# A change to a kernel

A Trainium2 kernel in raw Bass. Each change is traced through the code before it is run; then its result is given, and at the end why.

## The inputs

From the reference program:

~~~python
D_MODEL = 1024
BATCH = 1
SEQ = 512
DEPTH = 1
MEM_LEN = 256
POOL_WINDOWS = (2, 4, 8, 16)
POOL_GROUPS = 4
POOL_GROUP_DIM = D_MODEL // 8
POOL_DIM = POOL_GROUPS * POOL_GROUP_DIM
MLA_HEADS = 8
QK_NOPE_DIM = 128
QK_ROPE_DIM = 64
V_HEAD_DIM = 128
Q_LORA_RANK = 384
KV_LORA_RANK = 256
MLA_V_DIM = MLA_HEADS * V_HEAD_DIM
ROPE_THETA = 10000.0
Q_BLOCK = 128
XATTN_HEADS = 4
XATTN_HEAD_DIM = 128
XATTN_DIM = XATTN_HEADS * XATTN_HEAD_DIM
N_BRANCHES = 3
IN_SPLIT_SIZES = (POOL_DIM, Q_LORA_RANK, KV_LORA_RANK, QK_ROPE_DIM, XATTN_DIM, N_BRANCHES * D_MODEL)
D_IN = sum(IN_SPLIT_SIZES)
N_GROUPS = 4
EXPERTS_PER_GROUP = 8
N_EXPERTS = N_GROUPS * EXPERTS_PER_GROUP
TOP_K = 2
D_EXPERT = D_MODEL // 4
MOE_BLOCK = 128
RMS_EPS = 1e-6
NEG_INF = -1e30
DEPTH_2 = 2
HEAD_DIM = 64
A_Q_HEADS = 8
A_KV_HEADS = 2
WINDOW = 128
B_HEADS = 8
WIN_ROWS = 8
WIN_COLS = 16
QCOLS = 16
KCOLS = QCOLS + WIN_COLS
C_Q_HEADS = 8
C_KV_HEADS = 2
A_Q = A_Q_HEADS * HEAD_DIM
BRANCH_WIDTH = A_Q
def setup_inputs(seed=0):
    out = dict(first_inputs(seed))
    for name, value in second_inputs(seed + 1).items():
        if name != "x":
            out[name + "_2"] = value
    return out
def setup_inputs(seed=0):
    import zlib
    import numpy as np
    out = dict(_drawn_inputs(seed))
    spreads = {}
    factors = {'gate_b': 3.481,
     'q_norm_g': 3.494,
     'mem_norm_g': 3.924,
     'b_router_group': 5.914,
     'b_router_expert': 4.364,
     'ffn1_norm_2': 4.73,
     'mix_norm_2': 8.0,
     'sink_a_2': 8.0,
     'rpb_b_2': 6.037,
     'qnorm_c_2': 8.0,
     'knorm_c_2': 8.0,
     'ffn2_norm_2': 4.974,
     'final_norm_2': 2.728}
    for name, (base, spread) in spreads.items():
        noise = np.random.default_rng([zlib.crc32(name.encode()), seed]).standard_normal(out[name].shape)
        drawn = base * np.exp(spread * noise) if base else spread * noise
        out[name] = __import__('jax').numpy.asarray(drawn.astype(out[name].dtype))
    for name, factor in factors.items():
        out[name] = (out[name] * factor).astype(out[name].dtype)
    return out
~~~

## The kernel

This version passes the check below. Parts that the changes do not touch are left out, as marked.

~~~python
import math
from contextlib import ExitStack, contextmanager
import numpy as np
import concourse.bass as bass
from concourse import mybir
F32 = mybir.dt.float32
F32R = mybir.dt.float32r
I32 = mybir.dt.int32
ALU = mybir.AluOpType
ACT = mybir.ActivationFunctionType
AX = mybir.AxisListType
P = 128
# ... lines 13 to 41 left out
ACC_T, ACC_O = 2, 3
# ... lines 43 to 45 left out
for _name, _n in (("ident", P), ("ones", P), ("pairs", P), ("rot64", P), ("rot32", P),
# ... lines 47 to 65 left out
class Tally:
# ... lines 67 to 89 left out
    def loop(self, eng, times, first=0, **per):
        per = {(("acc", int(k[3:])) if k.startswith("acc") else k): v for k, v in per.items()}
        assert per["panel"] % 2 == 0, "a loop's body takes panels from both slots alike"
        before = dict(self.n)
        self.turn = first
        with eng.Fori(0, times) as i:
# ... lines 96 to 101 left out
        for k, did in did_all.items():
            if did:
                self.n[k] = before.get(k, 0) + did * times
# ... lines 105 to 158 left out
def build(nc, mem, x, meta, positions, tables, g1, g2, tab, w8, w11, wexp, y, rows_in, rows_out):
# ... lines 160 to 164 left out
    with ctx:
# ... lines 166 to 211 left out
        ps = ctx.enter_context(nc.psum_tensor("ps", [P, 2 * N_ACC, BANK], F32))
        def table(name):
            return const[:, COLUMNS[name][0]:COLUMNS[name][0] + COLUMNS[name][1]]
        ident, ones, pairs = table("ident"), table("ones"), table("pairs")
# ... lines 216 to 279 left out
        e_in = [[sem(f"e_in{i}_{j}") for j in range(2 * PARTS)] for i in range(2)]
# ... lines 281 to 292 left out
        a_turned = sem("a_turned")
        a_ready = sem("a_ready")
# ... lines 295 to 399 left out
                for i in range(4):
                    n = P * (i + 1)
                    tok = slice(P * i, n)
                    steps.append(Step(
                        P, [(qb[:, half, tok], kb[:, half, 0:n], 0), (qb[:, 2 + half, tok], kr[:, 0:n], 0)], 0, n,
                        [P * j for j in range(i + 1)],
                        [(P * i, 0, P, [vb[:, half, j, :] for j in range(i + 1)], True, True)],
                        192 ** -0.5, "mask", masks[:, SEQ - n:SEQ], opens=i == 0, closes=i == 3, to=half))
            return steps
        def mem_steps():
            steps = []
            for hd in range(2):
                for i in range(4):
                    steps.append(Step(
                        P, [(qb[:, hd, P * i:P * (i + 1)], kb[:, hd, 0:MEM], 0)], 0, MEM, [0, P],
                        [(P * i, 0, P, [vb[:, hd, j, :] for j in range(2)], True, True)],
                        128 ** -0.5, opens=i == 0, closes=i == 3, to=hd))
            return steps
        def out_chunk(kind, base, s):
            where = {"mla": base * 2 + s.to, "mem": base * 2 + (MEM_O + s.to)}[kind]
            return slice(None), bass.ds(where, 1), slice(0, SEQ)
        def stretch(tile, at, n=E_COLS):
            dims = tile[:, :, :] if len(tile.shape) == 3 else tile[:, :, :, :]
            flat_ = dims.rearrange("p a b -> p (a b)") if len(tile.shape) == 3 else dims.rearrange("p a b c -> p (a b c)")
            return flat_[:, at:at + n]
        ident_r = stretch(hid_hi, PARTS * W_COLS, P)
        e_w = [[[tile[:, W_COLS * i:W_COLS * (i + 1)] for i in range(PARTS)] for tile in (e_hid_hi, e_hid_lo)],
               [[stretch(merged, 0, W_COLS), stretch(merged, W_COLS, W_COLS), e_h_hi[:, 0:W_COLS]],
                [e_h_lo[:, 0:W_COLS], e_h_lo[:, W_COLS:2 * W_COLS], e_h_hi[:, W_COLS:2 * W_COLS]]]]
        o_w = [e_w_hi[:, 0:W_COLS], e_w_lo[:, 0:W_COLS]]
        x_rows = [stretch(qb, 0), stretch(qb, E_COLS)]
        y_rows = [stretch(kb, 0), stretch(vb, 0)]
        h_rows = x_rows + y_rows
        x_cols = [stretch(aux, 0), p_all[:, 0:E_COLS], s_all[:, 0:E_COLS]]
        picked = [[stretch(merged, E_COLS * i) for i in range(4)], x_rows + x_cols[0:2]]
        indices = flat(cs[:, :, :]).bitcast(I32)
        row_index, weight_index = indices[:, 0:2 * STEPS], indices[:, 2 * STEPS:2 * STEPS + PARTS * OVERFLOW]
        past = p_all[:, 512:512 + 8 * (STEPS + 1)].rearrange("p (a n) -> p a n", a=8)
        in_step = p_all[:, 768:768 + 8 * STEPS].rearrange("p (a n) -> p a n", a=8)
        e_act = [t32[:, i, 0:2 * P] for i in range(2)]
        a_cols = [t32[:, 2, 2 * P * i:2 * P * (i + 1)] for i in range(2)]
        o_act, o_cols = (t32[:, i, 2 * P:4 * P] for i in range(2))
        def place(n):
            return 3 * (n // 2) + 2 * (n % 2)
        def o_place(m):
            return 3 * m + 1
        def out_place(n):
            return place(n) - (n == BASE_STEPS - 1)
        def o_out_place(m):
            return o_place(m) + (m == OVERFLOW // 2 - 1)
        def e_used(n, i):
            return (up_used, 2 * n + i + 1) if i < 2 else (down_used, out_place(n) + 1)
        token_root = s_all[:, 440:444]
        logits_turned = p_all[0:N_GROUPS + EXPERTS, 0:SEQ]
        last_root = qb[:, 3, 0:SEQ]
        joint_sum = qb[:, 2, 0:SEQ]
        joint_gain, joint_weight = s_all[:, 448:448 + DC], sinks[:, 0:DC]
        def last_squares(c):
            return merged[:, c, :] if c else kb[:, 0, :]
        def squares_of(c):
            return s_sb[:, 2 * (c % 2), 0:L]
        block = ctx.enter_context(nc.Block())
        @block.tensor
        def _(pe):
            T = Tally()
            def halves(n):
                return [(0, 0, HALF), (1, HALF, HALF)] if n == L else [(0, 0, n)]
            def panel():
                slot = T.n.get("panel", 0) % 2
                pe.wait_ge(lo_done, T.next("panel") + 2)
                return slot
            def take(b=None):
# ... lines 472 to 477 stand in the diff
                return hi[:, j, at:at + n], lo[:, j, at:at + n]
            def high_then_low(b, n, weights, acts, low):
                last = len(weights) - 1
                for k, ((wh, _), parts) in enumerate(zip(weights, acts)):
                    for i, v in enumerate(parts):
                        for bank, at, m in halves(n):
                            pe.matmul(ps[:, 2 * b + bank, 0:m], wh, v[:, at:at + m], start=(k == 0 and i == 0), stop=False)
                pe.wait_ge(lo_done, low)
                for k, ((_, wl), (ah, _)) in enumerate(zip(weights, acts)):
                    for bank, at, m in halves(n):
                        ins = pe.matmul(ps[:, 2 * b + bank, 0:m], wl, ah[:, at:at + m], start=False, stop=k == last)
                ins.then_inc(acc_full[b], 1)
            def product(b, n, weights, acts, ready=None):
                last = len(weights) - 1
                for k, ((wh, wl), (ah, al)) in enumerate(zip(weights, acts)):
                    if ready is not None:
                        pe.wait_ge(ready[0], ready[1] + k + 1)
                    for i, (u, v) in enumerate(((wh, ah), (wh, al), (wl, ah))):
                        for bank, at, m in halves(n):
                            ins = pe.matmul(ps[:, 2 * b + bank, 0:m], u, v[:, at:at + m],
                                            start=(k == 0 and i == 0), stop=(k == last and i == 2))
                ins.then_inc(acc_full[b], 1)
            def turn_values(vT, tiles, b=None):
                pe.wait_ge(raw_q, T.next("raw"))
                b = take(b)
                for t, (at, _) in enumerate(tiles):
                    ins = pe.transpose(ps[:, 2 * b + t // 4, P * (t % 4):P * (t % 4 + 1)], vT[:, at:at + P], ident)
                ins.then_inc(acc_full[b], 1)
            def h(k, n, at=0):
                return pair(h_hi, h_lo, k, n, at)
            def h_all(n, at=0):
                return [h(k, n, at) for k in range(DC)]
            def norm_sum(n, src=None):
                pe.wait_ge(sums_ready, T.next("sums"))
                b = take()
                src = merged[:, 0, :] if src is None else src
                for bank, at, m in halves(n):
                    ins = pe.matmul(ps[:, 2 * b + bank, 0:m], ones, src[:, at:at + m], start=True, stop=True)
                ins.then_inc(acc_full[b], 1)
            def small(lhs, rhs, n, b=None):
                pe.wait_ge(raw_q, T.next("raw"))
                b = take(b)
                for bank, at, m in halves(n):
                    ins = pe.matmul(ps[:, 2 * b + bank, 0:m], lhs, rhs[:, at:at + m], start=True, stop=True)
                ins.then_inc(acc_full[b], 1)
            def linear(n, acts, ready=None):
                if ready is None:
                    slot = T.n.get("panel", 0) % 2
                    panel_of = T.next("panel")
                    pe.wait_ge(hi_done, panel_of)
                    high_then_low(take(), n, [w(slot, k) for k in range(len(acts))], acts, panel_of + 2)
                    return
                slot = panel()
                product(take(), n, [w(slot, k) for k in range(len(acts))], acts, ready)
            def attention(steps):
                pe.wait_ge(q_ready, T.next("q"))
                def scores(t):
                    s, b = steps[t], take(t % 2)
                    out = acc_flat(b)
                    last_of = {col: i for i, (_, _, col) in enumerate(s.scores)}
                    seen = set()
                    for i, (lhs, rhs, col) in enumerate(s.scores):
                        ins = pe.matmul(out[0:s.M, col:col + rhs.shape[-1]], lhs, rhs,
                                        start=col not in seen, stop=last_of[col] == i)
                        seen.add(col)
                    ins.then_inc(acc_full[b], 1)
                def turn(t):
                    s = steps[t]
                    pe.wait_ge(probs_ready, T.next("probs"))
                    take(ACC_T)
                    out = acc_flat(ACC_T)
                    for m, col in enumerate(s.turns):
                        ins = pe.transpose(out[:, P * m:P * (m + 1)], s_sb[:, t % (AHEAD + 1), col:col + P], ident)
                    ins.then_inc(acc_full[ACC_T], 1)
                def sum_values(t):
                    s = steps[t]
                    pe.wait_ge(acc_free[ACC_T], turned[t] + 1)
                    if s.opens:
                        take(ACC_O)
                    out = acc_flat(ACC_O)
                    for col, row, n, tiles, starts, stops in s.values:
                        for m, v in enumerate(tiles):
                            ins = pe.matmul(out[:, col:col + n], v, pT[:, t % 2, m, row:row + n],
                                            start=starts and m == 0, stop=stops and m == len(tiles) - 1)
                    if s.closes:
                        ins.then_inc(acc_full[ACC_O], 1)
# ... lines 564 to 569 stand in the diff
                    turn(t)
                    turned[t] = T.now(("acc", ACC_T))
                    if t:
                        sum_values(t - 1)
                sum_values(len(steps) - 1)
            def paired_attention(pairs, shape, begun=None):
                scored, turned, exped = T.now("p_max"), T.now("p_turned"), T.now("p_exp")
                copied, inverted = T.now("p_copied"), T.now("p_inverse")
                for b in (0, 1, ACC_T):
                    pe.wait_ge(acc_free[b], T.now(("acc", b)) + 1)
                def scores(t):
                    s = pairs[t]
                    if shape.wide and t:
                        pe.wait_ge(p_max, scored + 2 * t)
                    elif t > 1:
                        pe.wait_ge(p_max, scored + 2 * (t - 1))
                    for k, (keys, col) in enumerate(s.keys):
                        for h in range(2):
                            rhs = keys(h)
                            n = rhs.shape[-1] if len(rhs.shape) == 2 else rhs.shape[-1] * rhs.shape[-2]
                            ins = pe.matmul(scores_of(shape, t, h)[:, col:col + n], s.query(h), rhs,
                                            start=True, stop=True)
                            if k == len(s.keys) - 1:
                                ins.then_inc(p_scores, 1)
                def turn(t, h):
                    s = pairs[t]
                    pe.wait_ge(p_exp, exped + 2 * t + h + 1)
                    if shape.wide and h:
                        pe.wait_ge(p_copied[0], copied + t + 1)
                    elif t:
                        pe.wait_ge(p_copied[1 if shape.wide else h], copied + t)
                    for m, col in enumerate(s.turns):
                        ins = pe.transpose(turned_of(shape, h)[:, P * m:P * (m + 1)],
                                           slot_of(shape, t, h)[:, col:col + P], ident)
                    ins.then_inc(p_turned, 1)
                def values(t):
                    s = pairs[t]
                    for h in range(2):
                        pe.wait_ge(p_copied[h], copied + t + 1)
                    if s.to == "meta":
                        take(ACC_T)
                        result, spread_to = 2 * P, 3 * P
                    else:
                        if s.opens:
                            take(ACC_O)
                        result, spread_to = 2 * ACC_O, 2 * ACC_O + 1
                    last = len(s.tiles) - 1
                    for m, tile in enumerate(s.tiles):
                        for h in range(2):
                            pe.matmul(s.out(h, result), vb_flat[:, P * tile + 64 * h:P * tile + 64 * h + 64],
                                      p_tiles(shape, t, h)[:, P * m:P * m + s.M], start=m == 0, stop=m == last)
                    pe.wait_ge(p_inverse, inverted + t + 1)
                    for h in range(2):
                        ins = pe.matmul(s.out(h, spread_to), inverse_of(t, h).to_broadcast([P, 64]), ident[:, 0:s.M],
                                        start=True, stop=True)
                    if s.closes:
                        ins.then_inc(acc_full[ACC_T if s.to == "meta" else ACC_O], 1)
                scores(0)
                if begun is not None:
                    begun()
                for t in range(len(pairs)):
                    if t + 1 < len(pairs):
                        if begun is not None and pairs[t + 1].late:
                            pe.wait_ge(q_ready, T.now("q") + 1)
                        scores(t + 1)
                    if begun is not None and t == 0:
                        pe.wait_ge(q_ready, T.next("q"))
                    turn(t, 0)
                    if shape.wide and t:
                        values(t - 1)
                    turn(t, 1)
                    if not shape.wide and t:
                        values(t - 1)
                values(len(pairs) - 1)
                for name, per in (("p_max", 2), ("p_turned", 2), ("p_exp", 2), ("p_copied", 1), ("p_inverse", 1)):
                    T.next(name, per * len(pairs))
                T.next("parts", sum(s.closes for s in pairs))
                if begun is not None:
                    T.next("q")
            def merge(n, o_at, deep, written=None, at=0):
                chunks = 2 * BRANCH_CHUNKS if deep else BRANCH_CHUNKS
                acts = [pair(hid_hi, hid_lo, o_at + k, n, at) for k in range(chunks)]
                written = written or (acc_free[ACC_O], T.now(("acc", ACC_O)) + 1)
                with T.loop(pe, 2, **(MERGE8 if deep else MERGE4)):
                    for two in range(2):
                        if deep:
                            for one in range(2):
                                linear(n, h_all(n))
                                pe.wait_ge(*written)
                                linear(n, acts)
                        else:
                            for one in range(2):
                                linear(n, h_all(n, at))
                            pe.wait_ge(*written)
                            slot = panel()
                            for one in range(2):
                                product(take(), n, [w(slot, 4 * one + k) for k in range(4)], acts)
            def out_proj(n):
                ready = (merged_ready, T.now("merged"))
                T.next("merged", DC)
                for d in range(DC):
                    ready = ready if d == 0 else None
                    linear(n, [pair(hid_hi, hid_lo, k, n) for k in range(DC)], ready)
            def normed():
                base = T.now("h")
                T.next("h", DC)
                return (h_ready, base)
            def sum_of(first, n, of, b):
                take(b)
                for c in range(DC):
                    pe.wait_ge(squares, first + c + 1)
                    ins = pe.matmul(ps[:, 2 * b, 0:n], ones, of[:, n * c:n * (c + 1)], start=c == 0, stop=c == DC - 1)
                ins.then_inc(acc_full[b], 1)
            sum_of(0, SEQ, x_squares, 2)
            x_written, mem_parts = (h_ready, 0), (h_ready, DC)
            T.next("h", 2 * DC)
            mn = [(flat(hid_hi[:, 0:4, :])[:, MEM * k:MEM * (k + 1)], flat(hid_lo[:, 0:4, :])[:, MEM * k:MEM * (k + 1)])
                  for k in range(DC)]
            tiles = token_tiles(False)
            for two in range(2):
                T.turn = 0
                linear(SEQ, h_all(SEQ), x_written if two == 0 else None)
# ... lines 692 to 697 stand in the diff
                for hd in range(2):
                    turn_values(t32[:, hd, :], tiles[:2])
                attention(mem_steps())
            mem_written = (acc_free[ACC_O], T.now(("acc", ACC_O)) + 1)
            for c in range(4):
                linear(SEQ, h_all(SEQ))
            norm_sum(SEQ, t32[:, 0, 0:SEQ])
            for c in range(2):
                linear(SEQ, h_all(SEQ))
            norm_sum(SEQ, qb[:, 3, 0:SEQ])
            small(table("rot64"), s_sb[:, 0, 0:SEQ], SEQ)
            merge(SEQ, MEM_O, False, mem_written)
            T.next("h", 5)
            pe.wait_ge(h_ready, T.now("h"))
            cq = [pair(hid_hi, hid_lo, 8 + k, SEQ) for k in range(3)]
            ckv = [pair(hid_hi, hid_lo, 11 + k, SEQ) for k in range(2)]
            with T.loop(pe, MLA_PAIRS, **MLA_LOOP):
                slot = panel()
                product(take(), SEQ, [w(slot, k) for k in range(3)], cq)
                slot = panel()
                for half in range(2):
                    product(take(), SEQ, [w(slot, 3 * half + k) for k in range(3)], cq)
                small(table("rot64"), t32[:, 2, 0:SEQ], SEQ)
                for one in range(2):
                    slot = panel()
                    for half in range(2):
                        product(take(), SEQ, [w(slot, 2 * half + k) for k in range(2)], ckv)
                for half in range(2):
                    turn_values(t32[:, half, :], tiles)
                attention(mla_steps())
            mla_written = (acc_free[ACC_O], T.now(("acc", ACC_O)) + 1)
            for g in range(4):
                linear(SEQ, h_all(SEQ))
            merge(SEQ, 0, True, mla_written)
            T.next("h", 4)
            pe.wait_ge(h_ready, T.now("h"))
            slot = panel()
            for g in range(4):
                b = take()
                product(b, SEQ, [w(slot, g)], [pair(hid_hi, hid_lo, O4 + g, SEQ)])
            T.next("h", 4)
            merge(SEQ, O4, False, (h_ready, T.now("h")))
            out_proj(SEQ)
            ready = normed()
            slot = panel()
            b = take()
            n = N_GROUPS + EXPERTS
            for k in range(DC):
                pe.wait_ge(ready[0], ready[1] + (k + 1))
                wh, wl = w(slot, k, n)
                ah, al = h(k, SEQ)
                for i, (u, v) in enumerate(((wh, ah), (wh, al), (wl, ah))):
                    ins = pe.matmul(ps[0:n, 2 * b, :], u, v, start=(k == 0 and i == 0), stop=(k == DC - 1 and i == 2))
            ins.then_inc(acc_full[b], 1)
            pe.wait_ge(sums_ready, T.next("sums"))
            b_sums = take()
            for u in range(4):
                ins = pe.matmul(ps[:, 2 * b_sums, u:u + 1], merged[:, 0, P * u:P * (u + 1)], ones[:, 0:1], start=True, stop=True)
            ins.then_inc(acc_full[b_sums], 1)
            pe.wait_ge(acc_free[b], T.n[("acc", b)] + 1)
            b = take()
            for t in range(4):
                ins = pe.transpose(ps[:, 2 * b, n * t:n * (t + 1)], logits_turned[:, P * t:P * (t + 1)], ident[0:n, 0:n])
            ins.then_inc(acc_full[b], 1)
            pe.wait_ge(ident_ready, 1)
            for t in range(4):
                take(t)
                for c in range(DC):
                    out = acc_flat(t)[:, P * c:P * (c + 1)]
# ... lines 767 to 782 stand in the diff
            def turn_x(s):
                pe.wait_ge(x_row_in[s % 2], 16 * (s // 2) + 16)
                if s:
                    pe.wait_ge(x_ready, s)
                for c in range(DC):
                    ins = pe.transpose(acc_flat(0)[:, P * c:P * (c + 1)], x_rows[s % 2][:, P * c:P * (c + 1)], ident)
                ins.then_inc(x_turned, 1)
            def up_half(to, i, x_at, weights):
                for k in range(4 * i, 4 * i + 4):
                    cols = slice(BANK * (k % 4), BANK * (k % 4 + 1))
                    for e in range(2):
                        ins = pe.matmul(ps[CAP * e:CAP * (e + 1), to, :], x_at[:, P * k + CAP * e:P * k + CAP * (e + 1)],
                                        weights[e][:, cols], start=k == 0, stop=k == DC - 1)
                return ins
            def down_rows(a_at, weights):
                for f in range(2):
                    for half in range(2):
                        for e in range(2):
                            at = E_COLS * f + BANK * half
                            ins = pe.matmul(ps[CAP * e:CAP * (e + 1), 4 + half, :], a_at[:, P * f + CAP * e:P * f + CAP * (e + 1)],
                                            weights[e][:, at:at + BANK], start=f == 0, stop=f == 1)
                return ins
            def turn_a(of):
                for f in range(2):
                    ins = pe.transpose(ps[:, 6, P * f:P * (f + 1)], of[:, P * f:P * (f + 1)], ident)
                return ins
            def gate_up(n, i):
                if i == 0:
                    pe.wait_ge(x_ready, place(n) + 1)
                    if n > 1:
                        pe.wait_ge(a_done, n - 1)
                for e in range(2):
                    pe.wait_ge(e_in[n % 2][PARTS * e + i], 16 * (n // 2) + 16)
                up_half(2 + n % 2, i, x_cols[n % 2], [e_w[n % 2][e][i] for e in range(2)]).then_inc(up_used, 1)
            def turn(n):
                pe.wait_ge(a_done, n + 1)
                if n % 2:
                    pe.wait_ge(a_ready, n)
                elif n:
                    pe.wait_ge(o_ready, n // 2)
                turn_a(e_act[n % 2]).then_inc(a_turned, 1)
            def down(n):
                pe.wait_ge(a_ready, n + 1)
                if n:
                    pe.wait_ge(y_row, out_place(n))
                for e in range(2):
                    pe.wait_ge(e_in[n % 2][PARTS * e + 2], 16 * (n // 2) + 16)
                down_rows(a_cols[n % 2], [e_w[n % 2][e][2] for e in range(2)]).then_inc(down_used, 1)
            def o_gate_up(m, i):
                if i == 0:
                    pe.wait_ge(x_ready, o_place(m) + 1)
                    if m:
                        pe.wait_ge(o_done, m)
                for e in range(2):
                    pe.wait_ge(o_in[e], 16 * (PARTS * m + i) + 16)
                up_half(7, i, x_cols[2], o_w).then_inc(o_used, 1)
            def o_turn(m):
                pe.wait_ge(o_done, m + 1)
                pe.wait_ge(a_ready, 2 * m + 2)
                turn_a(o_act).then_inc(o_turned, 1)
            def o_down(m):
                pe.wait_ge(o_ready, m + 1)
                pe.wait_ge(y_row, o_out_place(m))
                for e in range(2):
                    pe.wait_ge(o_in[e], 16 * (PARTS * m + 2) + 16)
                down_rows(o_cols, o_w).then_inc(down_used, 1)
            for b in range(N_ACC):
# ... lines 850 to 855 stand in the diff
                gate_up(n, 0)
                if m:
                    o_turn(m - 1)
                gate_up(n, 1)
                turn_x(o_place(m))
                if m:
                    o_down(m - 1)
                turn_x(place(n + 1))
                if m:
# ... lines 865 to 870 stand in the diff
                    turn_x(place(n + 2))
                down(n)
                turn(n + 1)
                o_gate_up(m, 1)
            down(n + 1)
            o_turn(m)
            o_down(m)
# ... lines 878 to 883 stand in the diff
                    if t == 3 and c % 2:
# ... lines 885 to 890 stand in the diff
                pe.matmul(ps[0:P // 2, 2 * b, :], ones[:, 0:P // 2], sq[:, META:L], start=c == 0, stop=c == DC - 1)
                pe.matmul(ps[upper, 2 * b, :], joint_weight[:, c:c + 1].to_broadcast([P, P // 2]), sq[:, META:L],
                          start=c == 0, stop=c == DC - 1)
                ins = pe.matmul(ps[upper, 2 * b + 1, 0:META], ones[:, 0:P // 2], sq[:, 0:META], start=c == 0, stop=c == DC - 1)
            ins.then_inc(acc_full[b], 1)
            pe.wait_ge(joint_ready, 1)
            b = take()
            pe.matmul(ps[:, 2 * b, :], ones, joint_sum, start=True, stop=True).then_inc(acc_full[b], 1)
            def ffn(n=L):
                ready = normed()
                for g in range(GROUPS):
                    T.turn = 0
                    base = T.now("hid")
                    def unit():
                        linear(n, h_all(n))
                        linear(n, h_all(n))
                        T.next("hid")
                    linear(n, h_all(n), ready if g == 0 else None)
                    if g == 0:
                        norm_sum(n)
                    linear(n, h_all(n))
                    T.next("hid")
                    with T.loop(pe, UNITS // 2 - 1, **FFN_IN):
                        unit()
                        unit()
                    unit()
                    unit()
                    def down(ready=None):
                        linear(n, [pair(hid_hi, hid_lo, k, n) for k in range(UNITS)], ready)
                    with T.loop(pe, 3, first=2, **FFN_OUT):
                        down((hid_ready, base))
                        down()
                    down()
                    down()
            def mixer(n, at):
                meta = n == L
                ready = normed()
                tiles = token_tiles(True)
                for kind in "abc":
                    rot = table("rot64")
                    if kind == "b":
                        with T.loop(pe, 2, **(PAIRED_LOOP if meta else CLOSING_LOOP)):
                            for c in range(2):
                                linear(L, h_all(L))
                                linear(n, h_all(n, at))
                                pe.wait_ge(raw_q, T.next("raw"))
                                b = take(0)
                                pe.transpose(ps[:, 2 * b, 0:P], t32[:, 0, 0:P], ident).then_inc(acc_full[b], 1)
                                linear(L, h_all(L))
                                b = take()
                                for m in range(8):
                                    ins = pe.transpose(acc_flat(b)[:, P * m:P * (m + 1)],
                                                       v_blocks[:, P * m:P * (m + 1)], ident)
                                ins.then_inc(acc_full[b], 1)
                                pe.wait_ge(q_ready, T.next("q"))
                                paired_attention(blocked_pairs(meta), BLOCKED_B)
                    else:
                        def head_sums():
                            pe.wait_ge(squares, T.next("squares"))
                            b = take()
                            for bank, at, m in halves(L):
                                ins = pe.matmul(ps[:, 2 * b + bank, 0:m], pairs, squares_of(0)[:, at:at + m],
                                                start=True, stop=True)
                            ins.then_inc(acc_full[b], 1)
                        def query_sums(j):
                            pe.wait_ge(squares, T.next("squares"))
                            b = take()
                            for i in range(4):
                                ins = pe.matmul(ps[:, 2 * b, 2 * i:2 * i + 2],
                                                squares_of(j + 1)[:, META + P * i:META + P * (i + 1)], pairs[:, ::64],
                                                start=True, stop=True)
                            if j == 3 and meta:
                                ins = pe.matmul(ps[0:4 * META, 2 * b, 8:10], meta_squares, pairs[:, ::64],
                                                start=True, stop=True)
                            ins.then_inc(acc_full[b], 1)
                        linear(L, h_all(L), ready if kind == "a" else None)
                        if kind == "a":
                            norm_sum(L)
                        linear(n, h_all(n, at))
                        if kind == "a":
                            linear(n, h_all(n, at))
                        else:
                            head_sums()
                        small(rot_k if kind == "c" else rot, t32[:, 0, :], L)
                        for j in range(4):
                            if j == 3:
                                linear(L, h_all(L))
                            elif kind == "c" or j:
                                linear(n, h_all(n, at))
                            if kind == "c":
                                query_sums(j)
                            small(rot_q if kind == "c" else rot, t32[:, (j + 1) % 3, at:L], n, ACC_O if j == 3 else None)
                        pe.wait_ge(q_ready, T.next("q"))
                        paired_attention(grouped_pairs(kind, meta), GROUPED_A if kind == "a" else GROUPED_C,
                                         lambda: turn_values(aux_flat, tiles, ACC_O))
                    merge(n, O4, False, (parts_ready, T.now("parts")), at)
                out_proj(n)
            pe.wait_ge(const_in, 2 * 16)
            T.next("squares", 3 * DC)
            for layer in range(LAYERS - 1):
                ffn()
                mixer(L, 0)
                ffn()
# ... lines 994 to 999 stand in the diff
            T = Tally()
            def split(m, count, width=PANEL):
                slot = m % 2
                act.wait_ge(raw_in[slot], 16 * count + 16)
                act.activation(w_hi[:, slot, 0:width * P], raw[:, slot, 0:width * P], ACT.Copy).then_inc(hi_done, 1)
            def full(b=None):
                b, k = T.acc(b)
                act.wait_ge(acc_full[b], k)
                return b, k
            def last_of_panel(b=None, then=PANEL):
                b, k = full(b)
                T.next("panel")
                split(T.n["panel"] + 1, T.half("panel", 1), then)
                return b, k
            def root(b, out, n, of):
                act.activation(out, acc(b, n), ACT.Sqrt, bias=table("eps"), scale=1.0 / of).then_inc(acc_free[b], 1)
            def norm(n, n_squares=0, src=None, of=D, to_h=False, to=None):
                if n_squares:
                    act.wait_ge(src_ready, T.next("src"))
                    for c in range(n_squares):
                        act.activation(merged[:, c, 0:n], src(c), ACT.Square).then_inc(squares, 1)
                b, k = full()
                root(b, as_acc(t32[:, 1, 0:n], n) if to is None else to, n, of)
                if to_h:
                    for c in range(DC):
                        act.wait_ge(normed_chunk, T.next("normed"))
                        act.activation(h_hi[:, c, 0:n], t32[:, 2 * (c % 2), 0:n], ACT.Copy).then_inc(normed_hi, 1)
            def attention(steps, kind, base=0):
                def exps(t):
                    s = steps[t]
                    b, k = T.acc(t % 2)
                    act.wait_ge(max_ready, T.next("max"))
                    at = t % (AHEAD + 1)
                    top, total = stat[0:s.M, 0, at:at + 1], stat[0:s.M, 1, at:at + 1]
                    out = s_sb[0:s.M, at, s.lo:s.hi + (s.sink is not None)]
                    if s.mode == "plain":
                        act.activation(out, acc_flat(b)[0:s.M, s.lo:s.hi], ACT.Exp, bias=top,
                                       scale=s.scale, accum_out=total).then_inc(acc_free[b], 1)
                    else:
                        act.activation(out, out, ACT.Exp, bias=top, scale=-1.0,
                                       accum_out=total).then_inc(exp_done, 1)
                def turned(t):
                    s = steps[t]
                    full(ACC_T)
                    n = len(s.turns)
                    out = ps[:, 2 * ACC_T:2 * ACC_T + 2, :].rearrange("p a c -> p (a c)")[:, 0:n * P]
                    out = out.rearrange("p (m q) -> p m q", q=P)[:, :, 0:s.M]
                    act.activation(pT[:, t % 2, 0:n, 0:s.M], out, ACT.Copy).then_inc(acc_free[ACC_T], 1)
                def high_out(s):
                    b, k = full(ACC_O)
                    T.next("o_hi")
                    act.activation(hid_hi[out_chunk(kind, base, s)], acc_flat(b)[:, 0:BANK].rearrange("p (c q) -> p c q", c=1),
                                   ACT.Copy).then_inc(out_hi_done, 1)
                exps(0)
                for t in range(len(steps)):
                    if t + 1 < len(steps):
                        exps(t + 1)
                    turned(t)
                    if t and steps[t - 1].closes:
                        high_out(steps[t - 1])
                high_out(steps[-1])
            def paired_attention(pairs, shape):
                base, turned = T.now("p_max"), T.now("p_turned")
                def exp(t, h):
                    s = pairs[t]
                    act.wait_ge(p_max, base + 2 * t + h + 1)
                    top, total = top_of(t, h)[0:s.M], total_of(t, h)[0:s.M]
                    out = slot_of(shape, t, h)[0:s.M, 0:s.n + (s.sink is not None)]
                    act.activation(out, out, ACT.Exp, bias=top, scale=-1.0, accum_out=total).then_inc(p_exp, 1)
                def keep(t):
                    s = pairs[t]
# ... lines 1071 to 1075 left out
                def keep_inverse(t):
# ... lines 1077 to 1080 left out
                    else:
                        full(ACC_O)
                        act.activation(spread[:, 0:BANK], ps[:, 2 * ACC_O + 1, :], ACT.Copy).then_inc(p_spread, 1)
# ... lines 1084 to 1119 left out
            def several(n, then=PANEL):
                for _ in range(n):
# ... lines 1122 to 1160 left out
            with T.loop(act, MLA_PAIRS, **MLA_LOOP) as g:
# ... lines 1162 to 1165 left out
                for _ in range(2):
                    full()
                    last_of_panel()
                for _ in range(2):
# ... lines 1170 to 1271 left out
            def mixer(layer, n, at):
                meta = n == L
                for kind in "abc":
# ... lines 1275 to 1291 left out
                    else:
# ... lines 1293 to 1307 left out
                        if kind == "a":
# ... lines 1309 to 1312 left out
                            for j in range(1, 4):
                                several(1)
                                T.acc(ACC_O if j == 3 else None)
                            T.next("raw", 6)
                        else:
# ... lines 1318 to 1323 left out
                            for j in range(4):
# ... lines 1325 to 1328 left out
                                T.acc(ACC_O if j == 3 else None)
                            T.next("raw")
                        T.acc(ACC_O)
# ... lines 1332 to 1361 left out
        def _(ve):
# ... lines 1363 to 1460 left out
            def attention(steps, kind, base=0):
# ... lines 1462 to 1491 left out
                def finish(s):
                    b, k = skip(ACC_O)
# ... lines 1494 to 1496 left out
                    ve.tensor_tensor(hid_lo[at], src, hid_hi[at].bitcast(F32), ALU.subtract).then_inc(acc_free[ACC_O], 1)
# ... lines 1498 to 1507 left out
            def paired_attention(pairs, shape, where, begun=None, later=None):
# ... lines 1509 to 1542 left out
                def weigh_out(t):
# ... lines 1544 to 1547 left out
                    else:
                        n, src, by = BANK, ps[:, 2 * ACC_O, :], spread
                        b, k = full(ACC_O)
# ... lines 1551 to 1954 left out
            ve.tensor_scalar(ident_r, ident, 1.0, None, ALU.mult).then_inc(ident_ready, 1)
# ... lines 1956 to 2063 left out
            def mixer(n, at):
# ... lines 2065 to 2070 left out
                for kind in "abc":
# ... lines 2072 to 2162 left out
                    turned_part(t32[:, 2, at:L], n, ACC_O, at)
# ... lines 2164 to 2168 left out
                    def values():
                        copy_values(ACC_O)
# ... lines 2171 to 2243 left out
        def _(pool):
# ... lines 2245 to 2323 left out
        def _(sp):
# ... lines 2325 to 2404 left out
def constant_tables():
# ... lines 2406 to 2410 left out
    put("ident", np.eye(P))
# ... lines 2412 to 2435 left out
    after = np.where(p[None, :] <= p[:, None], 0, NEG)
    put("causal", np.concatenate([np.zeros((P, SEQ - P)), after], axis=1))
    before = np.where(p[None, :] >= p[:, None], 0, NEG)
# ... lines 2439 to 2543 left out
        both = np.concatenate([a["w_gate_e"][0][e], a["w_up_e"][0][e]], axis=1)
# ... lines 2545 to 2602 left out
~~~

## The check

Each version is built for the chip and then run in the instruction-level simulator with its race detector on. The run must end, and the outputs must be finite and agree with the reference within bounds. A version can fail by a data race, a semaphore race, a deadlock, NaN or inf, wrong values, a read of memory that it has not written, or a refusal by the build. The simulator fills memory that was never written with NaN and refuses most reads of bytes that still belong to an earlier tile.

## Change 1, to the kernel above

~~~diff
--- before.py
+++ after.py
@@ -472,6 +472,9 @@
                 b, k = T.acc(b)
                 pe.wait_ge(acc_free[b], k)
                 return b
+            def busy(out, times):
+                for _ in range(times):
+                    pe.transpose(out, ident, ident)
             def w(slot, j, n=P):
                 return w_hi[:, slot, j * n:(j + 1) * n], w_lo[:, slot, j * n:(j + 1) * n]
             def pair(hi, lo, j, n, at=0):
@@ -564,6 +567,7 @@
                 turned = {}
                 for t in range(AHEAD):
                     scores(t)
+                busy(ps[:, 2 * ACC_O + 1, 0:P], 8)
                 for t in range(len(steps)):
                     if t + AHEAD < len(steps):
                         scores(t + AHEAD)
@@ -692,6 +696,7 @@
                 linear(SEQ, h_all(SEQ))
                 if two == 0:
                     sum_of(DC, MEM, mem_squares, 3)
+                    busy(ps[:, 7, 0:P], 36)
                 for hd in range(2):
                     linear(MEM, mn, mem_parts if two == 0 and hd == 0 else None)
                     linear(MEM, mn)
@@ -767,16 +772,18 @@
                     pe.matmul(out, h_hi[:, c, P * t:P * (t + 1)], ident_r, start=True, stop=False)
                     ins = pe.matmul(out, h_lo[:, c, P * t:P * (t + 1)], ident_r, start=False, stop=True)
                 ins.then_inc(acc_full[t], 1)
+            b = take()
+            busy(ps[:, 2 * b + 1, 0:P], 12)
             pe.wait_ge(counts_ready, 1)
             pe.wait_ge(route_in, 16)
-            b = take()
             pe.matmul(ps[:, 2 * b, 0:5 * EXPERTS], route_table("before"), t32[:, 2, 0:5 * EXPERTS], start=True, stop=False)
             for u in range(4):
                 picked_here = t32[:, 2, EXPERTS * u:EXPERTS * (u + 1)].unsqueeze(1).to_broadcast([P, 4 - u, EXPERTS])
                 ins = pe.matmul(ps[:, 2 * b, EXPERTS * (u + 1):5 * EXPERTS], ones, picked_here, start=False, stop=u == 3)
             ins.then_inc(acc_full[b], 1)
+            b = take()
+            busy(ps[:, 2 * b + 1, 0:P], 48)
             pe.wait_ge(counts_ready, 2)
-            b = take()
             for a in range(8):
                 ins = pe.matmul(ps[:, 2 * b, 0:2 * STEPS], at_column[:, a, :], at_step[:, a, :], start=a == 0, stop=a == 7)
             ins.then_inc(acc_full[b], 1)
@@ -850,6 +857,7 @@
                 pe.wait_ge(acc_free[b], T.n[("acc", b)] + 1)
             for b in range(N_ACC):
                 pe.wait_ge(acc_free[b], T.n[("acc", b)] + 1)
+            busy(ps[:, 7, 0:P], 40)
             turn_x(0)
             for m in range(OVERFLOW // 2):
                 n = 2 * m
@@ -865,6 +873,8 @@
                     down(n - 1)
                 turn(n)
                 gate_up(n + 1, 0)
+                if m == 0:
+                    busy(ps[:, 6, 3 * P:4 * P], 16)
                 o_gate_up(m, 0)
                 gate_up(n + 1, 1)
                 if n + 2 < BASE_STEPS:
@@ -878,6 +888,7 @@
             for b in range(N_ACC):
                 take(b)
             for t in range(4):
+                busy(ps[:, 0, 3 * P:4 * P], (78, 8, 3, 3)[t])
                 pe.wait_ge(summed, t + 1)
                 for c in range(DC):
                     ins = pe.transpose(ps[:, c, P * t:P * (t + 1)], picked[0][t][:, P * c:P * (c + 1)], ident)
@@ -885,6 +896,7 @@
                         ins.then_inc(acc_full[c // 2], 1)
             b = take()
             upper = slice(P // 2, P)
+            busy(ps[:, 2 * b + 1, P:2 * P], 27)
             for c in range(DC):
                 pe.wait_ge(squares, 2 * DC + c + 1)
                 sq = last_squares(c)
@@ -994,6 +1006,7 @@
             ffn()
             mixer(SEQ, META)
             ffn(SEQ)
+            busy(ps[:, 2 * 0 + 1, 0:P], 28)
             norm_sum(SEQ)
         @block.scalar
         def _(act):
~~~

### Trace

**Step 1. The hunks in order.**
- H1: new helper `busy(out, times)`. It issues `pe.transpose(out, ident, ident)` with no wait and no increment.
- H2: `attention`, after the first `AHEAD` scores: 8 transposes into bank 2·3+1 = 7, columns 0:128.
- H3: `two == 0`, after `sum_of(DC, MEM, mem_squares, 3)`: 36 into bank 7, 0:128.
- H4: routing. The first `b = take()` moves above `counts_ready` 1 and `route_in` 16, with 12 into bank 2b+1. The second `take()` moves above `counts_ready` 2, with 48 into its bank 2b+1.
- H5: before `turn_x(0)`: 40 into bank 7.
- H6: at m = 0, between `gate_up(n + 1, 0)` and `o_gate_up(m, 0)`: 16 into bank 6, 384:512.
- H7: in the `summed` loop: 78, 8, 3, 3 into bank 0, 384:512.
- H8: before the final squares of layer one: 27 into bank 2b+1, 128:256.
- H9: after `ffn(SEQ)`: 28 into bank 1, 0:128.

**Step 2. Operand legality and `ident`.** The output is a [128,128] fp32 slice of `ps` inside one bank. `ident` is a const table of 128 columns. `turn_values` already transposes fp32 data with `ident` into `ps`, so the form is legal. The earliest new read of `ident` is H3. Before it, PE has used `ones` in `sum_of`, and `linear(SEQ, h_all(SEQ), x_written)` has waited for `h_ready`. The visible root takes `bias=table("eps")` from the same const tensor. The names list starts with `ident`, then `ones`. The const DMA split is left out, but a first part holding `ones` and not its neighbour `ident` has no support in the printed lines.

**Step 3. What a transpose does to accumulation.** The Trainium skill's PSUM page says clearing of written bits reaches one 2 KiB bank on the quadrants touched. The danger is therefore an open accumulation group in the same bank. H2, H3, H5: bank 7. H4: bank 2b+1, while the counts matmuls accumulate in bank 2b. H8: the busy block precedes the c = 0 matmuls, which start with `start=c == 0`. H6: bank 6 holds no accumulating group, only `turn_a` transposes. H7: bank 0 gets only transposes. No open group is cut.

**Step 4. H2 and H3, bank 7.** Could another engine still read bank 7? For n = SEQ = 512, `halves` gives one piece in bank 2b. `turn_values` writes `2 * b + t // 4`; four tiles give t//4 = 0, and the memory version has two. Value sums write columns up to 512 of `acc_flat(3)`, hence bank 6. `high_out` reads `acc_flat(b)[:, 0:BANK]`, also bank 6. In layer one, before routing, no printed access reaches bank 7. For H3, `take(3)` inside `sum_of` also passed the initial `acc_free[3]`. First and second trips of the MLA loop are alike, since the helper keeps no tally. Bank 6 being read while bank 7 is written is a different bank, which the PSUM page allows.

**Step 5. H4, the moved takes.** Can moving them block? Nothing on PE stands between the old and new place except waits and busy transposes, and none of these signals. Every wait must be met before the same matmul in both versions. The tally order of the two `take()` calls is unchanged. Is bank 2b+1 free at that time? The earlier `take(t)` groups write P·8 = 1024 columns, both banks. `take()` waits for the count that hands the whole accumulator back. The evacuating instructions are left out; the one `acc_free` count per use is the protection. The second busy block uses the next accumulator under its own count, while the first one's bank 2b is read elsewhere.

**Step 6. H5.** The line above is `for b in range(N_ACC): pe.wait_ge(acc_free[b], T.n[("acc", b)] + 1)`. The first use waits for 1, so T.n+1 means every use is returned. Bank 7 is idle; `up_half(7, ...)` later starts with k == 0 on the same engine.

**Step 7. H6, bank 6.** Trip m = 0: n = 0. `turn(0)` waits `a_done` 1, writes bank 6 columns 0:256 and increments `a_turned`. Another engine then copies these to `a_cols` and raises `a_ready`. PE next runs `gate_up(1, 0)`, waiting `x_ready` at place(1)+1 = 3 and `e_in[1]` at 16. It issues 8 matmuls of 512 columns into bank 3, then the 16 transposes into bank 6, 384:512. Is `a_ready` 1 waited before? No printed line does so; the first is `down(0)`, later. The bytes are disjoint: 0:256 is read, 384:512 is written. The bank is the same, and the PSUM page calls simultaneous access by two engines there a collision. `x_ready` 3 may come from a copy ahead of the a-copy, since `turn_x(2)` precedes `turn(0)`; the evacuation code is left out.

**Step 8. H6 in time.** The read is short: 256 columns per partition, which the VectorE page puts at roughly 120 + 256 cycles, about 0.4 µs. Ahead of the busy block stand 8 matmuls of 512 columns, at least 216 ns warm each unless the two column halves overlap; even paired, that is near 0.9 µs, more if fp32 passes are slower. Both weight DMAs that `gate_up(1, 0)` uses are awaited too. The accesses are thus apart on the likely schedule, with no byte shared. A check that demands ordering by bank would object; one that looks for overlapping bytes or simultaneous access would not. This stays open as the principal risk.

**Step 9. H7.** At t = 0 the 78 transposes come before `summed` 1, and the `take(b)` counts did not move in the expert phase. Who last read bank 0? `turn_x` fills `acc_flat(0)`. The last is place(n+1) of the final m, and `gate_up(n + 1, 0)` waited `x_ready` for exactly that step, so the copy out is complete. At t = 3 the busy columns are overwritten by c = 0 before `acc_full[0]` rises at c = 1. At t = 1 and 2, columns 384:512 hold nothing yet. No reader exists.

**Step 10. H8 and H9.** H8 follows `b = take()`, so both banks are returned; META columns in 2b+1 are written afterwards with `start`. H9 has no take. Bank 1's last use was in layer two with L columns or in paired attention. During `ffn(SEQ)` accumulator 0 is taken repeatedly with its count, and those uses touch only bank 0. Their readers may still be in bank 0, a different bank.

**Step 11. Weighing.** No count changes, no wait is lost, no result byte is overwritten. The riskiest new access is H6 in bank 6. The bytes are kept apart by `turn_a` using only 0:2·P, and the time by `gate_up(n + 1, 0)` between, though no semaphore makes it certain. The forecast is a pass, with a PSUM bank conflict at H6 as the main alternative.

Verdict before the run: it passes the check (chance of passing: 64 in 100).

### Result

The version failed with a data race.

~~~text
PsumBankConflict: PSUM bank conflict (core 0): PE WRITE(ps) and the earlier DVE READ(ps) both use PSUM bank 6, partitions 0-31, and nothing orders them: the earlier instruction is DVE instruction #668 and engine PE is only synchronized with DVE instructions through #667.
Prior Instruction I-21202 : DVE TensorCopy wait:S[a_turned]>=1 out=[dt.float32@t32_set+1056:[[1584, 128], [1, 256]]] in=[dt.float32@ps_set+3072:[[4096, 128], [1, 256]]]  update:S[a_ready]++1
Current Instruction I-2422 :  PE Matmult out=[dt.float32@ps_set+3456:[[4096, 128], [1, 128]]] in=[dt.float32@const_set:[[650, 128], [1, 128]], dt.float32@const_set:[[650, 128], [1, 128]]] start_tensor_calc=True stop_tensor_calc=True is_transpose=True tile_size=(128, 128) tile_position=(0, 0) 
~~~

## Trying a fix

Step 7 found this fault. DVE #668 is the copy behind `a_turned` 1 that raises `a_ready`. PE is synchronized only through #667, so the H6 write conflicts in bank 6. A repair needs a reader-free bank; bank 7 qualifies until `o_gate_up(0, 0)` and, unlike an `a_ready` wait, adds no stall.

~~~diff
--- before.py
+++ after.py
@@ -875,5 +875,5 @@
                 gate_up(n + 1, 0)
                 if m == 0:
-                    busy(ps[:, 6, 3 * P:4 * P], 16)
+                    busy(ps[:, 7, 0:P], 16)
                 o_gate_up(m, 0)
                 gate_up(n + 1, 1)
~~~

The `acc_free` waits before H5 cover bank 7's earlier readers, and H5 already writes it. No printed expert matmul before `o_gate_up(0, 0)` fills it for a reader; that group then opens on PE with `start=k == 0` and overwrites all 512 columns. No count or wait changes. The remaining risk is a later fault hidden by this one, in H7, H8 or H9, whose evacuating code is left out; a pass is likely. Chance of passing: 86 in 100.

The patched version passed the check.

The run confirms that moving H6 to bank 7 removes the conflict and that H7, H8 and H9 pass with it; it was not run on a chip. This cures the fault: the block no longer writes the bank that the DVE copy reads, no order is added, and all 16 transposes keep their place. That no other engine has an unordered access to bank 7 at that point rests on left-out lines; the passing run bears it out. The try's "A repair needs a reader-free bank" is too strong: a PE wait for `a_ready` 1 before the block would also order the write after the copy. That such a wait would stall was not tested.

## Why change 1 failed

The deciding rule is in the Trainium skill's PSUM page: two engines that access one bank and quadrant must be ordered, whatever the columns. Before the change PE wrote bank 6 in the expert phase only through `turn_a`. After `turn(0)` its next writes there are in `turn(1)`, and both `down(0)` and `turn(1)` wait for `a_ready` 1 first. The busy block came ahead of both waits.

On a chip the hazard is real: the page reports error 1004 and mostly wrong reads even for disjoint columns. It strikes only if the accesses overlap in time, which nothing forbids; not run.

The trace in hindsight. Step 7 found the pair, the missing `a_ready` wait and the bank rule. Step 8 then went wrong with "The accesses are thus apart on the likely schedule". It put an estimate of about 0.4 µs against 0.9 µs in the place of an ordering, and left open whether the check goes by bank. The check's list of failures does not name a PSUM bank conflict, but it does name a data race, and the PSUM page's rule is to guard PSUM with semaphores by bank and quadrant, not by address. Step 11 repeated the error: it said rightly that no semaphore makes the gap certain, yet counted the time as kept apart by `gate_up(n + 1, 0)` and forecast a pass.

Step 9 took `place(n+1)` of the last trip as the last `turn_x`. That needs `n + 2 < BASE_STEPS` to be false there, and the value of `BASE_STEPS` is not printed. The patched version keeps that block and passed. The other counts hold: place(1) + 1 = 3, 8 matmuls into bank 3, and (120 + 256)/0.96 ≈ 392 ns.

To carry over. When filler PE writes are put into a PSUM bank, list every other engine's access to that bank in the quadrants written, whatever its columns. For each, find the semaphore wait that orders it: one that holds PE's write until the access is done, or one that holds the access until the write is done. Disjoint columns or an estimated time gap do not order them.
